# A change to a kernel

A Trainium2 kernel in raw Bass. Each change is traced through the code before it is run; then its result is given, and at the end why.

## The inputs

From the reference program:

~~~python
D_MODEL = 1024
BATCH = 1
SEQ = 512
DEPTH = 1
HEAD_DIM = 64
BRANCH_W = D_MODEL // 4
N_BRANCH = 4
N_HEADS = BRANCH_W // HEAD_DIM
SC_K = 3
SB_BLOCK = 128
SSM_GROUPS = 2
SSM_STATE = 64
SSM_CONV_K = 4
SSM_CHUNK = 256
SSM_CONV_DIM = BRANCH_W + 2 * SSM_GROUPS * SSM_STATE
MOBA_BLOCK = 256
MOBA_TOPK = 3
MOBA_QCHUNK = 128
SEQ_MULTIPLE = 256
FFN_HIDDEN = ((8 * D_MODEL + 3 * 256 - 1) // (3 * 256)) * 256
RMS_EPS = 1e-6
W_A_IN = 3 * BRANCH_W
W_B_IN = 3 * BRANCH_W
W_C_IN = BRANCH_W + SSM_CONV_DIM + N_HEADS
W_D_IN = 3 * BRANCH_W
W_G_IN = N_BRANCH * D_MODEL
IN_SPLITS = [W_A_IN, W_A_IN + W_B_IN, W_A_IN + W_B_IN + W_C_IN,
             W_A_IN + W_B_IN + W_C_IN + W_D_IN]
N_IN = W_A_IN + W_B_IN + W_C_IN + W_D_IN + W_G_IN
CHUNK = 64
EPS = 1e-6
ATT_HEADS = 16
ATT_KV_HEADS = 2
ATT_GROUP = ATT_HEADS // ATT_KV_HEADS
ATT_WIDTH = ATT_HEADS * HEAD_DIM
KV_WIDTH = ATT_KV_HEADS * HEAD_DIM
WINDOW = 128
WINDOW_CHUNKS = WINDOW // CHUNK
ROPE_THETA = 500000.0
def setup_inputs(seed=0):
    out = dict(first_inputs(seed))
    for name, value in second_inputs(seed + 1).items():
        if name != "x":
            out[name + "_2"] = value
    return out
def setup_inputs(seed=0):
    import zlib
    import numpy as np
    out = dict(_drawn_inputs(seed))
    spreads = {}
    factors = {'ssm_conv_b': 4.486,
     'ssm_norm_g': 6.155,
     'norm2_g': 4.616,
     'final_g': 2.75,
     'norm_g_2': 3.039,
     'b_merge_2': 24.563,
     'att_sinks_2': 64.0,
     'sg_b_2': 2.889,
     'sg_ln_g_2': 8.0,
     'sg_ln_b_2': 28.96}
    for name, (base, spread) in spreads.items():
        noise = np.random.default_rng([zlib.crc32(name.encode()), seed]).standard_normal(out[name].shape)
        drawn = base * np.exp(spread * noise) if base else spread * noise
        out[name] = __import__('jax').numpy.asarray(drawn.astype(out[name].dtype))
    for name, factor in factors.items():
        out[name] = (out[name] * factor).astype(out[name].dtype)
    return out
~~~

## The kernel

This version passes the check below. Parts that the changes do not touch are left out, as marked.

~~~python
import numpy as np
import concourse.bass as bass
from concourse import mybir
from contextlib import ExitStack
from dataclasses import dataclass
SEQ, DM = 512, 1024
P = 128
KD = DM // P
TT = SEQ // P
HEADS, DH = 4, 64
BW = HEADS * DH
FFN = 2816
# ... lines 13 to 17 left out
HALF = SEQ // 2
# ... lines 19 to 55 left out
def build_program(nc, x, par, cst1, cst2a, w_in, w_branch, w_o, w_gu, w_down, w_in2, sg_w, sg_b, ln_g,
# ... lines 57 to 62 left out
    with ctx:
# ... lines 64 to 67 left out
        def sem(name):
            if name not in sems:
                sems[name] = ctx.enter_context(nc.semaphore(name))
            return sems[name]
# ... lines 72 to 78 left out
        hh = place("hh", [P, KD, SEQ], 76, f32r)
        hl = place("hl", [P, KD, SEQ], 92, f32r)
# ... lines 81 to 83 left out
        sml = place("sml", [P, 256], 113)
        R = place("R", [P, SEQ], 114)
        Z0 = 116.0
        xtm = place("xtm", [P, TT, DM], Z0)
# ... lines 88 to 117 left out
        sqjunk = place("sqjunk", [P, DM], T0)
# ... lines 119 to 137 left out
        t_sum = [place(f"t_sum{i}", [P, 4, HALF], at) for i, at in enumerate((48, 52, 56, Z0 + 32))]
        t_lo = [place(f"t_lo{i}", [P, 4, HALF], at, f32r) for i, at in enumerate((48, 52, 56, Z0 + 32))]
# ... lines 140 to 148 left out
        lng = place("lng", [P, DM], Z0 + 68)
        lnb = place("lnb", [P, DM], Z0 + 72)
# ... lines 151 to 154 left out
        vg = place("vg", [P, TT, DM], Z0 + 32)
# ... lines 156 to 171 left out
        y2h, y2l = hh, hl
# ... lines 173 to 185 left out
        o_sum = [place(f"o_sum{i}", [P, 4, HALF], Z0 + at) for i, at in enumerate((80, 96, 64))]
        o_lo = [place(f"o_lo{i}", [P, 4, HALF], Z0 + at, f32r) for i, at in enumerate((80, 96, 64))]
        blk_v = [place(f"blk_v{i}", [P, 4, 512], Z0 + 32 + 8 * i) for i in range(2)]
        blk_v_lo = [place(f"blk_v_lo{i}", [P, 4, 512], Z0 + 32 + 8 * i, f32r) for i in range(2)]
        blk_a = [place(f"blk_a{i}", [P, 2, 512], Z0 + at) for i, at in enumerate((92, 100))]
        blk_a_lo = [place(f"blk_a_lo{i}", [P, 2, 512], Z0 + at, f32r) for i, at in enumerate((92, 100))]
# ... lines 192 to 195 left out
        blk_b = [place(f"blk_b{i}", [P, 2, 512], Z0 + at) for i, at in enumerate((64, 68, 90, 94))]
        q_hi = place("q_hi", [P, 4, 512], Z0, f32r)
        x_hi = [place(f"x_hi{i}", [P, 4, 512], Z0 + at, f32r) for i, at in enumerate((84, 72))]
        xr = [place(f"xr{t}", [P, DM], Z0 + 16 + 4 * t) for t in range(4)]
        fg2b = place("fg2b", [P, DM], Z0 + 68)
        sq_junk = place("sq_junk", [P, 512], Z0 + 104)
# ... lines 202 to 212 left out
        ss = sml[:, 0:4]
        rcol = sml[:, 4:8]
        dtv = sml[:, 8:24]
        dta = sml[:, 24:40]
        dts = sml[:, 40:56]
        dts2 = sml[:, 56:72]
        dtq = sml[:, 72:88]
        adt = sml[:, 88:104]
        adt_past = sml[:, 40:52]
        acs = sml[:, 104:120]
        ealog = sml[:, 120:124]
        fgng = sml[:, 124:132]
        mmx = sml[:, 132:136]
        mnm = sml[:, 136:140]
        mls = sml[:, 140:144]
        mrl = sml[:, 144:148]
        wnm = sml[:, 148:156]
        wls = sml[:, 156:164]
        wsum = sml[:, 72:88]
        wmx = sml[:, 8:72].rearrange("p (m h e i) -> p m h e i", m=8, h=2, e=2)
        ln_sum = sml[:, 172:176]
        ln_neg = sml[:, 176:180]
        ln_sq = sml[:, 180:184]
# ... lines 236 to 241 stand in the diff
        M = [mix01[:, 0:512], mix01[:, 512:1024]] + [ctx.enter_context(nc.psum_tensor(f"mix{i}", [P, 512], f32)) for i in (2, 3)]
        SQ0, SQ1, SQ2 = M[0:2], M[0:2], M[2:4]
        TURN = (M[0], M[1], M[2], M[3], G[1], G[2], G[3], M[0])
        STEPS = KD * TT
        W_AT = ((12,), (4, 20), (12,), (4, 20))
        W_END = STEPS + 5
        w_score = mix01[:, :].rearrange("p (h e c) -> p h e c", h=2, e=2)
        def w_min(v):
            return wnm[:, 4 * (v % 2):4 * (v % 2) + 4].rearrange("p (h e) -> p h e", h=2)
        def w_sums(v):
            return wsum[:, 8 * (v % 2):8 * (v % 2) + 8].rearrange("p (h e i) -> p h e i", h=2, e=2)
        def w_total(v):
            return wls[:, 4 * (v % 2):4 * (v % 2) + 4].rearrange("p (h e) -> p h e", h=2)
        def w_from(s):
            return P if s % TT == 0 else 0
# ... lines 257 to 264 left out
        def head_rows(h):
            return slice(64 * (h % 2), 64 * (h % 2) + 64)
# ... lines 267 to 298 left out
        T_END = tiles_before(N_UNITS)
        SEVEN = []
# ... lines 301 to 308 left out
        HIDDEN = [group("hidden", n0 + (0 if f else 2), part - (0 if f else 2)) for f, (n0, part, h0) in enumerate(ffn_units)]
# ... lines 310 to 365 left out
        L_P1, L_P5, L_P2, L_P3, L_P7, L_P6, L_P4 = range(7)
        R2, R3 = n_o2 % 2, (n_o2 + 1) % 2
        whole = lambda t: [t[:, 0:2, :], t[:, 2:4, :]]
        BLOCK = {L_P1: whole(blk_v[0]), L_P5: [a[:, :, :] for a in blk_a], L_P2: whole(wide(raw, R3)), L_P3: whole(wide(raw, R2)),
                 L_P7: whole(blk_v[1]), L_P6: whole(blk_q), L_P4: whole(blk_w[R3])}
        LOW = {L_P1: whole(blk_v_lo[0]), L_P5: [a[:, :, :] for a in blk_a_lo], L_P2: whole(blk_r_lo[R3]), L_P3: whole(blk_r_lo[R2]),
               L_P7: whole(blk_v_lo[1]), L_P6: whole(blk_q_lo), L_P4: whole(wide(wlo, R3))}
        HIGH = {L_P1: x_hi[0], L_P5: wide(whi, R2), L_P2: wide(wlo, R2), L_P3: wide(whi, R3), L_P7: x_hi[1], L_P6: q_hi, L_P4: x_hi[0]}
        HIGH_AT = {i: 5 * len(SEVEN) + 1 + n for n, i in enumerate((L_P1, L_P7, L_P5, L_P2, L_P3, L_P4, L_P6))}
        LOW_AT = {L_P1: ("s3_lo", len(SEVEN) + 1), L_P7: ("s3_lo", len(SEVEN) + 2), L_P2: ("s3_lo", len(SEVEN) + 3), L_P4: ("s3_lo", len(SEVEN) + 4),
                  L_P5: ("s_lo", 3 * len(SEVEN) + 1), L_P3: ("s_lo", 3 * len(SEVEN) + 2), L_P6: ("s_lo", 3 * len(SEVEN) + 3)}
        B1, B2 = M[0:2], M[2:4]
        B3, B4 = [[bank_of(T_END + 2 * i + t) for t in range(2)] for i in range(2)]
        TURN_BANK = B4 + B1
        TURNS = ((2, 0), (2, 1), (0, 0), (0, 1), (1, 0), (1, 1), (3, 0), (3, 1))
        N_SEVEN = len(SEVEN)
        C_END = SEVEN[-1].c0 + sums_of(SEVEN[-1].kind)
        p1_s, p5_s = (lambda t: blk_v[0][:, t, :]), (lambda t: blk_v[0][:, 2 + t, :])
        def kept(m):
            return slice(0, HALF if m < 4 else SEQ)
        K_GROUPS = (slice(0, 2), slice(2, 4))
        def later(ks):
            return slice(4 + ks.start, 4 + ks.stop)
# ... lines 389 to 394 left out
        def _(sp):
# ... lines 396 to 398 left out
            def load(n, src, dst=None):
                sp.dma_start(raw[:, n % 2] if dst is None else dst, src).then_inc(sem(f"raw_in{n % 2}"), 16)
# ... lines 401 to 416 left out
            for n, c in enumerate(a_cols):
                if n >= 1:
                    slot_free(n)
                    if c is None:
                        for i, cv in enumerate((IN_VD, IN_VB)):
# ... lines 422 to 433 left out
            def stream(n0, count, sources):
                with sp.Fori(0, count // 2) as i:
                    for j in range(2):
# ... lines 437 to 441 left out
                        for src, dst in parts:
                            sp.dma_start(dst, src).then_inc(sem(f"raw_in{slot}"), 16)
            def tiles_of(w, c0, k0=0, k=KD, dst=raw, at=0):
                return lambda u, slot: (cols(w, u * UC + c0, UC, k0, k), dst[:, slot, at:at + k])
# ... lines 446 to 451 left out
            for q, br in enumerate(ORDER[:2]):
                for u in range(4):
                    n = n_b0 + 4 * q + u
                    slot_free(n)
                    load(n, cols(w_in, IN_G + br * DM + u * UC, UC))
# ... lines 457 to 465 left out
            for q, br in enumerate(ORDER[2:], 2):
                stream(n_b0 + 4 * q, 4, both(tiles_of(w_in, IN_G + br * DM), tiles_of(w_branch[br], 0, 0, 2, raw_b)))
            stream(n_c0, 4, both(tiles_of(w_o, 0)))
            sp.wait_ge(sem("tile_done"), tiles_before(n_c0))
            for f, (n0, part, h0) in enumerate(ffn_units):
# ... lines 471 to 475 left out
                if f < len(FFN_PARTS) - 1:
# ... lines 477 to 480 left out
                    for i, (k0, side) in enumerate(((0, 0), (0, 1), (4, 1), (4, 0))):
# ... lines 482 to 500 left out
            def stream_pairs(n0, first, second):
                with sp.Fori(0, 4) as p:
                    for j, (w, c0) in enumerate((first, second)):
# ... lines 504 to 513 left out
            for p in range(4):
                for j, c0 in enumerate((I2_Q, I2_ZA)):
# ... lines 516 to 557 left out
            for t, h, done, count in ((2, 0, "out_dve", 1), (2, 1, "out_act", 1), (3, 0, "out_dve", 2), (3, 1, "out_act", 2),
                                      (0, 0, "row_pre", 15), (0, 1, "out_dve", 3), (1, 0, "out_act", 3), (1, 1, "out_dve", 4)):
                sp.wait_ge(sem(done), count)
                sp.dma_start(out[t * P:(t + 1) * P, h * 512:(h + 1) * 512], xr[t][:, h * 512:(h + 1) * 512]).then_inc(sem("o_out"), 16)
            sp.wait_ge(sem("o_out"), 256)
        @block.gpsimd
        def _(pool):
# ... lines 565 to 616 left out
            def seven_group(units, after):
# ... lines 618 to 624 left out
                for u, nx in zip(units, units[1:] + [None]):
                    third_rest(u)
                    if nx:
                        if u.i:
                            pool.wait_ge(sem("c_sum"), u.c0)
# ... lines 630 to 638 left out
            for f, (n0, part, h0) in enumerate(ffn_units):
# ... lines 640 to 646 left out
            def block_rest(i):
                pool.wait_ge(sem("s_hi"), HIGH_AT[i])
                for k in range(4):
                    h, c = k // 2, k % 2
                    last = nc.gpsimd.tensor_tensor(LOW[i][h][:, c, :], BLOCK[i][h][:, c, :], as_f32(HIGH[i][:, k, :]), sub)
# ... lines 652 to 661 left out
            def add_rows(t, h, kept_product, op):
                o = xr[t][:, h * 512:(h + 1) * 512]
# ... lines 664 to 677 left out
            block_rest(L_P4)
            pool.wait_ge(sem("c2_in"), 80)
            for t, h, count in ((1, 0, 2), (0, 0, 2), (2, 1, 4), (3, 1, 6)):
                pool.wait_ge(sem("row_sq"), count)
                o = xr[t][:, h * 512:(h + 1) * 512]
                tt(o, o, fg2b[:, h * 512:(h + 1) * 512], mult).then_inc(sem("row_pre"), 1)
            pool.wait_ge(sem("R2"), 4)
            pool.wait_ge(sem("row_pre"), 12)
            o = xr[0][:, 0:512]
            tt(o, o, rcol[:, 0:1].broadcast_to((P, 512)), mult).then_inc(sem("row_pre"), 1)
# ... lines 688 to 692 left out
        for h in range(HEADS):
            for slots, st in (((25 + 2 * h, 26 + 2 * h, 27 + 2 * h), "mo"), ((34 + 3 * h, 36 + 3 * h, 37 + 3 * h), "st")):
                for i, at in enumerate(slots):
# ... lines 696 to 705 left out
        def _(pe):
            mm = nc.tensor.matmul
            def gemm_fm(T, n, s, xh, xl, kts, col, first, whi_=whi, wlo_=wlo, hooks=None, ready=None):
# ... lines 709 to 716 left out
                for k in range(kts):
# ... lines 718 to 720 left out
                    mm(bank[:, :], w, xh[:, k, :], start=(k == 0), stop=False)
                    mm(bank[:, :], w, xl[:, k, :], start=False, stop=False)
# ... lines 723 to 726 left out
                for k in range(kts):
                    last = mm(bank[:, :], wlo_[:, s, k, col:col + P], xh[:, k, :], start=False, stop=(k == kts - 1))
# ... lines 729 to 731 left out
            def wide_unit(n, half, T0, hook):
                s = n % 2
                for t in range(TT):
                    o, tok = bank_of(T0 + t)[:, :], slice(t * P, (t + 1) * P)
# ... lines 736 to 739 left out
                    for i in range(4):
                        w = whi[:, s, 2 * i:2 * i + 2, :].rearrange("p a c -> p (a c)")
                        mm(o, hh[:, 4 * half + i, tok], w, start=(half == 0 and i == 0), stop=False)
                        mm(o, hl[:, 4 * half + i, tok], w, start=False, stop=False)
                    if t == 0:
                        pe.wait_ge(sem("lo_done"), 2 * n + 2)
                    for i in range(4):
                        w = wlo[:, s, 2 * i:2 * i + 2, :].rearrange("p a c -> p (a c)")
                        last = mm(o, hh[:, 4 * half + i, tok], w, start=False, stop=(half == 1 and i == 3))
# ... lines 749 to 753 left out
            def unit_fm(n, xh=hh, xl=hl, kts=KD, after=None, hooks=None, ready=None):
                for j in range(2):
                    gemm_fm(tiles_before(n) + j, n, n % 2, xh, xl, kts, j * P, j == 0, hooks=None if j else hooks,
# ... lines 757 to 759 left out
            def unit_last_k(n, xh, xl, kts, ready, between=None, between_at=0, hooks=None):
                last_k, s = kts - 1, n % 2
                tiles = [(bank_of(tiles_before(n) + j), j * P) for j in range(2)]
                for j, (bank, col) in enumerate(tiles):
# ... lines 764 to 766 left out
                    for k in range(last_k):
# ... lines 768 to 770 left out
                        mm(bank[:, :], w, xh[:, k, :], start=(k == 0), stop=False)
                        mm(bank[:, :], w, xl[:, k, :], start=False, stop=False)
# ... lines 773 to 775 left out
                    for k in range(last_k):
                        mm(bank[:, :], wlo[:, s, k, col:col + P], xh[:, k, :], start=False, stop=False)
                    if between and j == between_at:
                        between()
                pe.wait_ge(sem(ready[0]), ready[1] + kts)
                for bank, col in tiles:
                    w = whi[:, s, last_k, col:col + P]
                    mm(bank[:, :], w, xh[:, last_k, :], start=False, stop=False)
                    mm(bank[:, :], w, xl[:, last_k, :], start=False, stop=False)
                    mm(bank[:, :], wlo[:, s, last_k, col:col + P], xh[:, last_k, :], start=False, stop=True).then_inc(sem("tile_done"), 1)
# ... lines 786 to 792 left out
            def first_tile():
# ... lines 794 to 806 left out
                for k in range(KD):
# ... lines 808 to 814 left out
                    for i in {KD - 2: range(0, 4), KD - 1: range(4, KD - 1)}.get(k, ()):
                        mm(bank[:, :], wlo[:, 0, i, 0:P], hh[:, i, :], start=False, stop=False)
                    pe.wait_ge(sem("h_lo"), k + 1)
                    mm(bank[:, :], whi[:, 0, k, 0:P], hh[:, k, :], start=(k == 0), stop=False)
                    mm(bank[:, :], whi[:, 0, k, 0:P], hl[:, k, :], start=False, stop=False)
                mm(bank[:, :], wlo[:, 0, KD - 1, 0:P], hh[:, KD - 1, :], start=False, stop=True).then_inc(sem("tile_done"), 1)
# ... lines 821 to 903 left out
            def attend(bank, v, probs, h, done):
                for n, (a, w) in enumerate(REG):
# ... lines 906 to 913 left out
                last.then_inc(sem(done), 1)
# ... lines 915 to 948 left out
            for n in range(N_A):
                def after(j, n=n):
                    if n == 1 and j == 0:
                        pe.wait_ge(sem("c1_in"), 16)
                        pe.wait_ge(sem("x_kept"), KD - 4)
                        pe.wait_ge(sem("rcol"), 1)
                        for t in range(TT):
                            last = nc.tensor.transpose(M[0][:, t * P:(t + 1) * P], rcol[:, t:t + 1].broadcast_to((P, P)), ident)
# ... lines 957 to 960 left out
                elif n == 0:
                    first_tile()
                    gemm_fm(1, 0, 0, hh, hl, KD, P, True)
                else:
                    unit_fm(n, after=after)
            for i in range(N_B):
# ... lines 967 to 969 left out
                for j in range(2):
                    T = tiles_before(n) + 2 * j
                    gemm_fm(T, n, s, hh, hl, KD, j * P, j == 0)
# ... lines 973 to 979 left out
            def seven_products(u, x, ready):
                n, w, T = u.n, u.w, u.T
                left, right = slice(0, HALF), slice(HALF, SEQ)
                x_a12, x_s2, w_a22, w_s4 = (right, left, left, right) if u.kind == "hidden" else (left, right, right, left)
# ... lines 984 to 1003 left out
                else:
                    pe.wait_ge(sem("c_sum"), SEVEN[w - 1].c0 + 1)
# ... lines 1006 to 1015 left out
                product(bank(u, Z)[:, right], S3, 5).then_inc(sem("tile_done"), 1)
                pe.wait_ge(sem("s_lo"), 3 * w + 3)
                product(bank(u, W)[:, w_s4], S4, 2).then_inc(sem("tile_done"), 1)
            def after_seven(u):
                pe.wait_ge(sem("p1_read"), u.w + 1)
                pe.wait_ge(sem("c_sum"), u.c0 + 1)
            def normed(xi, k):
                if xi < 3:
                    kt, tok = ((k, slice(0, HALF)), (k + 4, slice(0, HALF)), (k + 4, slice(HALF, SEQ)))[xi]
                    return hh[:, kt, tok], hl[:, kt, tok]
                return t_hi[:, xi - 3, k, :], t_lo[xi - 3][:, k, :]
            for f, (n0, part, h0) in enumerate(ffn_units):
                if f == 0:
# ... lines 1029 to 1033 left out
                    unit_last_k(n0, hh, hl, KD, ("h_lo", KD), sum_rows)
# ... lines 1035 to 1045 left out
            unit_last_k(n_e0, hh, hl, KD, ("h_lo", 2 * KD))
# ... lines 1047 to 1060 left out
            def w_scores(v):
# ... lines 1062 to 1069 left out
                for e in range(2):
                    for i in range(2):
# ... lines 1072 to 1074 left out
                        for h in range(2):
                            r = slice(64 * h, 64 * h + 64)
# ... lines 1077 to 1112 left out
            for p in range(4):
                n = n_qz + 2 * p
                for u in range(2):
                    for j in range(2):
                        gemm_fm(tiles_before(n + u) + j, n + u, (n + u) % 2, hh, hl, KD, j * P, j == 0,
# ... lines 1118 to 1126 left out
            def normed_2(xi, k):
                if xi < 3:
                    kt, tok = ((k, slice(0, HALF)), (k + 4, slice(0, HALF)), (k + 4, slice(HALF, SEQ)))[xi]
                    return hh[:, kt, tok], hl[:, kt, tok]
                if xi == 6:
                    return hh[:, k, HALF:], hl[:, k, HALF:]
# ... lines 1133 to 1148 left out
                seven_products(u, normed_2, made if u.first else {})
                if second_of(u)[0] == "u":
                    mixing(second_of(u)[1])
            after_seven(SECOND[-1])
            pe.wait_ge(sem("sg_lo"), KD)
            for p in range(4):
                unit_fm(n_gs + 4 + p, sgh, sgl)
            def turn_input(i):
                t, h = TURNS[i]
                if i < 2:
                    pe.wait_ge(sem("tile_free"), T_END)
                elif i < 4:
                    pe.wait_ge(sem("p1_read"), N_SEVEN + i - 1)
                else:
                    pe.wait_ge(sem("o_copied"), i - 3)
# ... lines 1164 to 1173 stand in the diff
                        mm(banks[t][:, :], xl[:, k, tok], high[:, k, :], start=False, stop=False)
                    if t == 0:
                        pe.wait_ge(sem(LOW_AT[i][0]), LOW_AT[i][1])
                    for k in range(4):
                        last = mm(banks[t][:, :], xh[:, k, tok], LOW[i][k // 2][:, k % 2, :], start=False, stop=(k == 3))
# ... lines 1179 to 1184 stand in the diff
            pe.wait_ge(sem("y2_lo"), 4)
            last_product(L_P1, B1, hh[:, 0:4, left], hl[:, 0:4, left])
            turn_pair(0)()
            pe.wait_ge(sem("t_lo"), 13)
            last_product(L_P5, B2, u_hi[:, 0], o_lo[0], turn_pair(2))
            turn_pair(4)()
            pe.wait_ge(sem("y2_lo"), KD)
            last_product(L_P2, B3, hh[:, 4:8, left], hl[:, 4:8, left], turn_pair(6))
            pe.wait_ge(sem("o_copied"), 6)
            last_product(L_P3, B4, hh[:, 4:8, right], hl[:, 4:8, right])
            pe.wait_ge(sem("t_lo"), 19)
            pe.wait_ge(sem("o_copied"), 8)
            last_product(L_P7, B1, u_hi[:, 2], o_lo[2])
# ... lines 1198 to 1204 stand in the diff
            def split(n, i=0):
                if n >= N_UNITS:
                    return
                act.wait_ge(sem(f"raw_in{n % 2}"), 32 * i + raw_count(n))
                if n in FIRST_HALF:
                    act.wait_ge(sem("half_done"), FIRST_HALF.index(n) + 1)
                elif n >= 2:
                    act.wait_ge(sem("tile_done"), 4 * i + tiles_before(n - 1))
                s = n % 2
                a = lambda t: t[:, s].rearrange("p k c -> p (k c)")
                if n_b0 <= n < n_c0:
                    fn(a(whi_b), a(raw_b), ACT.Copy)
                fn(a(whi), a(raw), ACT.Copy).then_inc(sem("hi_done"), 1)
            links = [0]
            def link(ins):
                links[0] += 1
                ins.then_inc(sem("act_link"), 1)
                act.wait_ge(sem("act_link"), links[0])
            def rsqrt(dst, mean_of, n):
                link(fn(dst, mean_of, ACT.Ln, scale=1.0 / n, bias=pcol("eps", 0)))
                return fn(dst, dst, ACT.Exp, scale=-0.5)
            def sigmoid(dst, src, scale=1.0):
                return fn(dst, src, ACT.Tanh, scale=scale)
# ... lines 1228 to 1231 left out
            for m in range(KD):
# ... lines 1233 to 1237 left out
                fn(hh[:, m, :], TURN[m][:, :], ACT.Copy, scale=pcol("g1", m)).then_inc(sem("h_hi"), 1)
# ... lines 1239 to 1244 left out
            for t in range(TT):
                if t >= 1:
                    act.wait_ge(sem("ss"), t)
                fn(sqjunk[:, :], xtm[:, t, :], ACT.Square, accum_out=ss[:, t:t + 1]).then_inc(sem("ss"), 1)
            act.wait_ge(sem("ss"), TT)
            rsqrt(rcol, ss, DM).then_inc(sem("rcol"), 1)
            fn(ealog, pcol("alog", 0, 4), ACT.Exp).then_inc(sem("rcol"), 1)
            act.preload_act_table_set(EXP_TANH)
            def st_dtT():
                act.wait_ge(sem("dt_abs"), 1)
                fn(dta, dta, ACT.Exp, scale=-1.0).then_inc(sem("dt_exp"), 1)
# ... lines 1256 to 1262 left out
            def st_mh1(h):
                act.wait_ge(sem("seg"), h + 1)
                fn(dec[:, :], dec[:, :], ACT.Exp).then_inc(sem("decay"), 1)
# ... lines 1266 to 1272 left out
            def st_mo1(h):
# ... lines 1274 to 1276 left out
                for c in range(TT):
                    b, o = QBANK[c]
                    a, w = QREG[c]
                    last = fn(mp[:, a:a + w], M[b][:, o:o + w], ACT.Exp, bias=mnm[:, c:c + 1], accum_out=mls[:, c:c + 1])
# ... lines 1281 to 1290 left out
            def out_hi(bank, done, dst, name, h):
                act.wait_ge(sem(done), h + 1)
                for part, acc in halves(bank, dst[head_rows(h), h // 2, :]):
# ... lines 1294 to 1297 left out
            def st_st1(h):
# ... lines 1299 to 1308 left out
                fn(stl[:, :], stl[:, :], ACT.Exp, scale=-1.0).then_inc(sem("st_act"), 1)
                act.wait_ge(sem("st_act"), 4 * h + 2)
                fn(stl[:, :], stl[:, :], ACT.Ln, bias=1.0).then_inc(sem("st_act"), 1)
                act.preload_act_table_set(EXP_TANH)
                act.wait_ge(sem("st_vec"), 3 * h + 3)
                fn(stl[:, :], stl[:, :], ACT.Exp).then_inc(sem("st_act"), 1)
# ... lines 1315 to 1328 left out
            def st_mh2(h):
                if h % 2:
                    act.wait_ge(sem("y_mid"), h // 2 + 1)
                    fn(msqh[:, h // 2, :], sz[:, h // 2, :], ACT.Square).then_inc(sem("y_sq"), 1)
                    fn(msq[:, h // 2, :], sz[:, h // 2, :], ACT.Square).then_inc(sem("y_sq"), 1)
# ... lines 1334 to 1354 left out
            for i in range(N_B):
                n = n_b0 + i
                for j in range(2):
# ... lines 1358 to 1362 left out
                    if i // 4 == 3:
                        m = t - 24
                        act.wait_ge(sem("m_sum"), m + 1)
                        fn(mh[:, m, :], merged[:, m, :], ACT.Copy, scale=0.5).then_inc(sem("m_hi"), 1)
                    run_mix(stages, 24 + t)
            for p in range(4):
                for j in range(2):
# ... lines 1370 to 1375 left out
                    fn(hh[:, m, :], xT[:, m, :], ACT.Copy, scale=pcol("g2", m)).then_inc(sem("h_hi"), 1)
                    fn(SQ0[m % 2][:, :], xT[:, m, :], ACT.Square).then_inc(sem("sq12"), 1)
                    fn(hn[:, m, :], xT[:, m, :], ACT.Copy, scale=pcol("g2", m)).then_inc(sem("hn"), 1)
# ... lines 1379 to 1381 left out
            rsqrt(R[:, :], M[0][:, :], DM).then_inc(sem("R2"), 1)
# ... lines 1383 to 1424 left out
            def first_product(u):
                act.wait_ge(sem("part_ps"), 5 * u.w + 1)
                if u.w:
                    act.wait_ge(sem("c_sum"), SEVEN[u.w - 1].c0 + 1)
                dst = p1_t if u.kind == "hidden" else p1_u
                fn(dst[:, :], bank(u, Y)[:, 0:HALF], ACT.Copy).then_inc(sem("p1_read"), 1)
# ... lines 1431 to 1464 left out
            def gate_silu(u):
                act.wait_ge(sem("c_sum"), u.c0 + 3)
# ... lines 1467 to 1471 left out
            for f, (n0, part, h0) in enumerate(ffn_units):
# ... lines 1473 to 1494 left out
                for m in range(KD):
# ... lines 1496 to 1499 left out
                    fn(hh[:, m, :], xT[:, m, :], ACT.Copy, scale=fgng[:, m:m + 1]).then_inc(sem("h_hi"), 1)
                    if m % 2 and m < KD - 1:
                        split(n + 2)
                    fn(SQ1[m % 2][:, :], xT[:, m, :], ACT.Square)
                    fn(SQ2[m % 2][:, :], xT[:, m, :], ACT.Square, scale=pcol("fg", m)).then_inc(sem("sq12"), 1)
# ... lines 1505 to 1507 left out
            link(fn(r1[:, :], M[0][:, :], ACT.Ln, scale=1.0 / DM, bias=pcol("eps", 0)))
            fn(r2[:, :], r1[:, :], ACT.Exp, scale=-1.0).then_inc(sem("rms12"), 1)
            act.wait_ge(sem("rms12"), 1)
            fn(r1[:, :], r1[:, :], ACT.Exp, scale=-0.5).then_inc(sem("rms12"), 1)
            act.wait_ge(sem("n3_var"), 1)
            rsqrt(r2[:, :], r2[:, :], DM).then_inc(sem("rms12"), 1)
# ... lines 1514 to 1520 left out
            def w_exp(v):
                act.wait_ge(sem("w_nm"), v + 1)
                for e in range(2):
# ... lines 1524 to 1526 left out
                    for h in range(2):
                        last = fn(wp[:, s % 3, h, w_from(s):], w_score[:, h, e, w_from(s):], ACT.Exp,
                                  bias=w_min(v)[:, h, e:e + 1], accum_out=w_sums(v)[:, h, e, 0:1])
                last.then_inc(sem("w_read"), 1)
                for h in range(2):
                    last = fn(w_sums(v)[:, h, :, 1], w_min(v)[:, h, :], ACT.Exp, bias=pcol("sink", 2 * (v // 2) + h))
# ... lines 1533 to 1581 left out
            for t in range(TT):
                act.wait_ge(sem("tile_free"), tiles_before(n_vs + 4))
                fn(vg[:, t, :], vg[:, t, :], ACT.Gelu, accum_out=ln_sum[:, t:t + 1]).then_inc(sem("vs_act"), 1)
            act.wait_ge(sem("ln_var"), 1)
            for t in range(TT):
                if t:
                    act.wait_ge(sem("vs_act"), TT + t)
                fn(mix01[:, :], vg[:, t, :], ACT.Square, bias=ln_neg[:, t:t + 1], accum_out=ln_sq[:, t:t + 1]).then_inc(sem("vs_act"), 1)
# ... lines 1590 to 1602 left out
            for high, src in zip(quadrants(hh), quadrants(hn2)):
                fn(high, src, ACT.Copy).then_inc(sem("t_hi"), 1)
# ... lines 1605 to 1614 left out
            def second_act(u):
                kind, p = second_of(u)
                for j in range(2):
# ... lines 1618 to 1622 left out
                    else:
                        g = tiles2(out_of(u))[:, j, :]
                        fn(g, g, ACT.Sigmoid, bias=pcol("bm", (8 if kind == "g" else 0) + 2 * p + j)).then_inc(sem("gm_act"), 1)
# ... lines 1626 to 1637 left out
            def keep_input(i):
                t, h = TURNS[i]
                act.wait_ge(sem("o_ps"), i + 1)
                fn(xr[t][:, h * 512:(h + 1) * 512], TURN_BANK[i % 4][:, :], ACT.Copy).then_inc(sem("o_copied"), 1)
            def block_high(i):
                for h in range(2):
                    last = fn(HIGH[i][:, 2 * h:2 * h + 2, :], BLOCK[i][h], ACT.Copy)
                last.then_inc(sem("s_hi"), 1)
            def first_high(g):
                act.wait_ge(sem("t_made"), 7 + g)
                fn(u_hi[:, 0, 2 * g:2 * g + 2], o_sum[0][:, 2 * g:2 * g + 2], ACT.Copy).then_inc(sem("t_hi"), 1)
            def sum_highs(g):
                ks = K_GROUPS[g]
                act.wait_ge(sem("t_made"), 9 + g)
                fn(u_hi[:, 1, ks], o_sum[1][:, ks], ACT.Copy).then_inc(sem("t_hi"), 1)
                fn(u_hi[:, 2, ks], o_sum[2][:, ks], ACT.Copy).then_inc(sem("t_hi"), 1)
                fn(y2h[:, ks, HALF:], y2[:, ks, HALF:], ACT.Copy).then_inc(sem("t_hi"), 1)
            def keep_product(done, dst, banks, t):
                act.wait_ge(sem("last_ps"), done)
                fn(dst(t), banks[t][:, :], ACT.Copy).then_inc(sem("p1_read"), 1)
            squares = [0]
            def square_row(t, h, done):
                act.wait_ge(sem("c_sum"), C_END + done)
                if squares[0]:
# ... lines 1662 to 1667 stand in the diff
                link(fn(rcol[:, t:t + 1], row_sq[:, t, h:h + 1], ACT.Ln, scale=1.0 / DM, bias=row_b[:, t:t + 1]))
                fn(rcol[:, t:t + 1], rcol[:, t:t + 1], ACT.Exp, scale=-0.5).then_inc(sem("R2"), 1)
            def row_out(t, h, root, pre):
                act.wait_ge(sem("R2"), root)
                act.wait_ge(sem("row_pre"), pre)
                o = xr[t][:, h * 512:(h + 1) * 512]
                fn(o, o, ACT.Copy, scale=rcol[:, t:t + 1]).then_inc(sem("out_act"), 1)
            split(n_gs + 5)
            act.wait_ge(sem("wT_in"), 176)
            act.wait_ge(sem("c_sum"), C_END)
            block_high(L_P1)
            y2_high(0)
            y2_high(1)
            split(n_gs + 6)
            first_high(0)
# ... lines 1683 to 1703 left out
            act.wait_ge(sem(f"raw_in{R2}"), raw_count(n_o2))
# ... lines 1705 to 1711 left out
            keep_input(5)
            act.wait_ge(sem("wT_in"), 240)
            block_high(L_P4)
            keep_input(6)
            keep_input(7)
            block_high(L_P6)
            square_row(0, 0, 1)
            square_row(1, 0, 2)
            square_row(2, 0, 9)
            square_row(2, 1, 10)
            row_root(2, 1)
            square_row(3, 0, 12)
            square_row(3, 1, 13)
            row_root(3, 1)
            row_out(2, 1, 2, 13)
# ... lines 1727 to 1734 stand in the diff
            v = nc.vector
            tt, ts, stt = v.tensor_tensor, v.tensor_scalar, v.scalar_tensor_tensor
            links = [0]
            def link(ins):
                links[0] += 1
                ins.then_inc(sem("dve_link"), 1)
                dve.wait_ge(sem("dve_link"), links[0])
            def tile_ready(T):
                dve.wait_ge(sem("tile_done"), T + 1)
            def scaled(T, dst, scale=None):
                tile_ready(T)
                if scale is None:
                    ins = tt(dst, bank_of(T)[:, :], R[:, :], ALU.mult)
                else:
                    ins = stt(out=dst, in0=bank_of(T)[:, :], scalar=scale, in1=R[:, :], op0=ALU.mult, op1=ALU.mult)
                ins.then_inc(sem("tile_free"), 1)
                dve.wait_ge(sem("tile_free"), T + 1)
            def scaled_tm(T, dsts, w):
                tile_ready(T)
                for i, (t, dst) in enumerate(dsts):
                    last = ts(dst, G[T % 4][:, i * w:(i + 1) * w], rcol[:, t:t + 1], None, ALU.mult)
# ... lines 1756 to 1759 left out
            for m in range(KD):
                dve.wait_ge(sem("h_hi"), m + 1)
                stt(out=hl[:, m, :], in0=TURN[m][:, :], scalar=pcol("g1", m), in1=as_f32(hh[:, m, :]),
# ... lines 1763 to 1777 left out
            def conv_a(f):
                link(tt(cbuf[:, f, 2:], cbuf[:, f, 2:], xa[:, f, :], ALU.mult))
                link(ts(xa[:, f, :], cbuf[:, f, 0:SEQ], pcol("ca", f), None, ALU.mult))
                for k in (1, 2):
                    link(stt(out=xa[:, f, :], in0=cbuf[:, f, k:k + SEQ], scalar=pcol("ca", 2 * k + f), in1=xa[:, f, :],
                             op0=ALU.mult, op1=ALU.add))
                tt(xa[:, f, :], xa[:, f, :], bgate[:, f, :], ALU.mult).then_inc(sem("ya"), 1)
            def silu_out(i, dst, val):
                dve.wait_ge(sem("sig"), i + 1)
                stt(out=dst, in0=etmp[:, :], scalar=1.0, in1=val, op0=ALU.add, op1=ALU.mult).then_inc(sem("silu"), 1)
            conv_dst = [xs[:, 0, :], xs[:, 1, :], bm[:, :], cm[:, :]]
            def conv_c(f):
                d = conv_dst[f]
                link(ts(d, xbuf[:, f, 0:SEQ], half_c[:, f:f + 1], half_c[:, 16 + f:17 + f], ALU.mult, ALU.add))
                for k in (1, 2, 3):
                    last = stt(out=d, in0=xbuf[:, f, k:k + SEQ], scalar=half_c[:, 4 * k + f:4 * k + f + 1], in1=d, op0=ALU.mult, op1=ALU.add)
# ... lines 1794 to 1799 left out
            def st_dtT():
# ... lines 1801 to 1813 left out
                for d in (15, 13, 11, 9, 7, 5, 3):
                    link(stt(out=dtq, in0=dtq, scalar=1.0 / d, in1=dts2, op0=ALU.add, op1=ALU.mult))
                link(stt(out=dtq, in0=dtq, scalar=1.0, in1=dts, op0=ALU.add, op1=ALU.mult))
                link(ts(dtv, dtv, 0.0, None, ALU.max))
                link(stt(out=dtv, in0=dtq, scalar=2.0, in1=dtv, op0=ALU.mult, op1=ALU.add))
                dve.wait_ge(sem("rcol"), 2)
                stt(out=adt.rearrange("p (t h) -> p t h", h=HEADS), in0=dtv.rearrange("p (t h) -> p t h", h=HEADS), scalar=-1.0,
# ... lines 1821 to 1846 left out
            def st_mh1(h):
# ... lines 1848 to 1852 left out
                for n, (a, w) in enumerate(REG):
# ... lines 1854 to 1860 left out
            def st_mh2(h):
# ... lines 1862 to 1864 left out
                for part, acc in halves(M[0], xs[r, f, :]):
                    last = stt(out=part, in0=part, scalar=prm[r, PAR["dsk"][0] + f:PAR["dsk"][0] + f + 1], in1=acc, op0=ALU.mult, op1=ALU.add)
# ... lines 1867 to 1874 left out
            def st_mn(g):
                dve.wait_ge(sem("yrstd"), g + 1)
                stt(out=sz[:, g, :], in0=sz[:, g, :], scalar=pcol("ng", g), in1=mrs[:, g, :], op0=ALU.mult, op1=ALU.mult)\
# ... lines 1878 to 1900 left out
            def out_lo(hi_name, dst_h, dst_l, name, h):
# ... lines 1902 to 1904 left out
                for (low, acc), (high, _) in zip(halves(M[3], dst_l[r, f, :]), his):
                    last = tt(low, acc, high, ALU.subtract)
# ... lines 1907 to 1972 left out
            for i in range(N_B):
                n, br = n_b0 + i, i // 4
                for j in range(2):
# ... lines 1976 to 1981 left out
                    if br == 0:
                        stt(out=merged[:, m, :], in0=g, scalar=1.0, in1=G[(T + 1) % 4][:, :], op0=ALU.add, op1=ALU.mult)\
                            .then_inc(sem("tile_free"), 1)
                    else:
                        stt(out=g, in0=g, scalar=1.0, in1=G[(T + 1) % 4][:, :], op0=ALU.add, op1=ALU.mult)\
# ... lines 1987 to 1989 left out
                        if br == 3:
                            last.then_inc(sem("m_sum"), 1)
                            for mm_ in ([m - 1] if m else []) + ([m] if m == KD - 1 else []):
                                dve.wait_ge(sem("m_hi"), mm_ + 1)
                                stt(out=ml[:, mm_, :], in0=merged[:, mm_, :], scalar=0.5, in1=as_f32(mh[:, mm_, :]),
# ... lines 1995 to 2007 left out
            for m in range(KD):
                add_residual(tiles_before(n_c0) + m, m)
                dve.wait_ge(sem("h_hi"), KD + m + 1)
                stt(out=hl[:, m, :], in0=xT[:, m, :], scalar=pcol("g2", m), in1=as_f32(hh[:, m, :]),
# ... lines 2012 to 2032 left out
            dve.wait_ge(sem("R2"), 1)
# ... lines 2034 to 2061 left out
            def scaled_sums(u):
                dve.wait_ge(sem("tile_free"), u.T + 2)
                tt(gate_of(u), gate_of(u), R[:, :], ALU.mult).then_inc(sem("c_sum"), 1)
# ... lines 2065 to 2070 left out
            def seven_group(units, after_1, after_2, held, after_3=lambda u: None):
                if units is not HIDDEN[0]:
                    sum_rest(units[0], S2)
                for u, nx in zip(units, units[1:] + [None]):
# ... lines 2075 to 2095 left out
                    tt(pair(U2, 5 + at) if hidden else pair2(o, V2), halves_of(bank(u, X)[:, :]),
                       (p1_t if hidden else p1_u)[:, :].unsqueeze(1).broadcast_to((P, 2, HALF)), ALU.add).then_inc(sem("c_sum"), 1)
                    if nx:
                        sum_rest(nx, S2)
                    dve.wait_ge(sem("c_sum"), u.c0 + 1)
                    dve.wait_ge(sem("tile_done"), u.T + 1)
                    tt(sev[:, U3, :] if hidden else parts2[:, V3, :], bank(u, Z)[:, HALF:], sev[:, U2, :] if hidden else parts2[:, V2, :],
                       ALU.add).then_inc(sem("c_sum"), 1)
                    dve.wait_ge(sem("c_sum"), u.c0 + 2)
# ... lines 2105 to 2118 left out
            for f, (n0, part, h0) in enumerate(ffn_units):
# ... lines 2120 to 2132 left out
                if f < len(FFN_PARTS) - 1:
                    def block_sum(m):
                        dst, src = ((2, 1), (1, 0), (0, 2), (3, 0))[m]
# ... lines 2136 to 2140 left out
                        tt(blk_b[dst][:, :, :], blk_b[dst][:, :, :], blk_b[src][:, :, :], ALU.add).then_inc(sem("o2_sum"), 1)
# ... lines 2142 to 2151 left out
                def second_sums(done, first=True, second=True):
                    if first:
                        dve.wait_ge(sem("sq12"), KD + done + 1)
                        accumulate(acc1, SQ1, done, KD + 2 * done)
                    if second:
                        accumulate(acc2, SQ2, done, KD + 2 * done)
                for m in range(KD):
# ... lines 2159 to 2162 left out
                    stt(out=hl[:, m, :], in0=xT[:, m, :], scalar=fgng[:, m:m + 1], in1=as_f32(hh[:, m, :]),
# ... lines 2164 to 2182 left out
            stt(out=key_s[:, :], in0=G[T % 4][:, :], scalar=DH ** -0.5, in1=cs2[:, 1, :], op0=ALU.mult, op1=ALU.mult)\
                .then_inc(sem("key_s"), 1)
            for kv in range(2):
                for half in range(2):
                    r = slice(64 * kv, 64 * kv + 64)
                    last = stt(out=k2[64 * half:64 * half + 64, kv, :], in0=G[T % 4][r, :], scalar=DH ** -0.5, in1=cs2[r, 0, :],
# ... lines 2189 to 2193 left out
            v.tensor_copy(rcol, M[2][:, :].rearrange("p (t c) -> p t c", t=TT)[:, :, 0]).then_inc(sem("rcol_read"), 1)
# ... lines 2195 to 2238 left out
            def w_slot(between=None):
# ... lines 2240 to 2243 left out
                if between:
                    between()
# ... lines 2246 to 2253 left out
            def gate_attention(p):
                for m in (2 * p, 2 * p + 1):
                    dve.wait_ge(sem("za_e"), m + 1)
                    stt(out=za_tile(m), in0=za_e[:, m % 2, :], scalar=1.0, in1=za_tile(m), op0=ALU.add, op1=ALU.mult)\
                        .then_inc(sem("za"), 1)
                dve.wait_ge(sem("za"), 2 * p + 2)
            for p in range(4):
# ... lines 2261 to 2277 left out
                def scale_x(j):
                    m = 2 * p + j
                    stt(out=xT[:, m, :], in0=xT[:, m, :], scalar=pcol("fg", m), in1=r1[:, :], op0=ALU.mult, op1=ALU.mult)\
# ... lines 2281 to 2306 left out
            for p in range(4):
                n = n_vs + p
                for t in range(TT):
                    if p % 2:
                        T = tiles_before(n - 1) + t
                        tile_ready(T)
                        ts(vg[:, t, p // 2 * 512:p // 2 * 512 + 512], bank_of(T)[:, :], rcol[:, t:t + 1], None, ALU.mult)\
# ... lines 2314 to 2320 left out
            def layer_norm_means():
                dve.wait_ge(sem("vs_act"), TT)
                ts(ln_neg, ln_sum, -1.0 / DM, None, ALU.mult).then_inc(sem("ln_var"), 1)
            def layer_norm_roots():
                dve.wait_ge(sem("vs_act"), 2 * TT)
                link(ts(lrs, ln_sq, 1.0 / DM, EPS, ALU.mult, ALU.add))
                v.reciprocal(lrs, lrs).then_inc(sem("ln_var"), 1)
            def layer_norm_first(t):
                dve.wait_ge(sem("ln_rs"), 1)
                link(stt(out=vg[:, t, :], in0=vg[:, t, :], scalar=ln_neg[:, t:t + 1], in1=lng[:, :], op0=ALU.add, op1=ALU.mult))
            def layer_norm_second(t):
                stt(out=vg[:, t, :], in0=vg[:, t, :], scalar=lrs[:, t:t + 1], in1=lnb[:, :], op0=ALU.mult, op1=ALU.add)\
                    .then_inc(sem("vb_ready"), 1)
            def normed_input():
                for k in range(KD):
                    if k == 4:
                        layer_norm_means()
                    last = stt(out=hn2[:, k, :], in0=xT[:, k, :], scalar=pcol("ng2", k), in1=r2[:, :], op0=ALU.mult, op1=ALU.mult)
# ... lines 2339 to 2350 left out
            def split_rest(i):
                dve.wait_ge(sem("t_hi"), i + 8)
                tt(quadrants(hl)[i], quadrants(hn2)[i], as_f32(quadrants(hh)[i]), ALU.subtract).then_inc(sem("t_lo"), 1)
# ... lines 2354 to 2431 left out
            def block_rest(i):
                dve.wait_ge(sem("s_hi"), HIGH_AT[i])
                for h in range(2):
                    last = tt(LOW[i][h], BLOCK[i][h], as_f32(HIGH[i][:, 2 * h:2 * h + 2, :]), ALU.subtract)
                last.then_inc(sem("s_lo"), 1)
            def first_sum(g):
                ks = slice(2 * g, 2 * g + 2)
                dve.wait_ge(sem("y2_sum"), ks.stop)
                tt(o_sum[0][:, ks], y2[:, ks, HALF:], y2[:, ks, 0:HALF], ALU.subtract).then_inc(sem("t_made"), 1)
            def first_rest(g):
                ks = slice(2 * g, 2 * g + 2)
# ... lines 2443 to 2469 left out
            def half_of(t, h):
                return xr[t][:, h * 512:(h + 1) * 512]
            def combine(dst, a, b, op, done):
                dve.wait_ge(sem("last_ps"), done)
                tt(dst, a, b, op).then_inc(sem("c_sum"), 1)
            def first_squares(rows, count):
                dve.wait_ge(sem("row_sq"), count)
                ts(row_b[:, rows], row_sq[:, rows, 0], 1.0 / DM, EPS, ALU.mult, ALU.add).then_inc(sem("row_b"), 1)
            def row_out(t, h, root):
                dve.wait_ge(sem("R2"), root)
                o = half_of(t, h)
                stt(out=o, in0=o, scalar=rcol[:, t:t + 1], in1=fg2b[:, h * 512:(h + 1) * 512], op0=ALU.mult, op1=ALU.mult)\
                    .then_inc(sem("out_dve"), 1)
            for t in range(2):
                dve.wait_ge(sem("row_pre"), 5 + t)
                combine(half_of(t, 0), B3[t][:, :], half_of(t, 0), ALU.add, 5 + t)
            for t in range(2):
                if t:
                    dve.wait_ge(sem("row_pre"), 9)
                combine(half_of(2 + t, 0), B4[t][:, :], half_of(2 + t, 0), ALU.add, 7 + t)
            first_squares(slice(0, 2), 2)
            for t in range(2):
                if t:
                    dve.wait_ge(sem("row_pre"), 10)
                combine(half_of(2 + t, 1), half_of(2 + t, 1), B1[t][:, :], ALU.subtract, 9 + t)
                combine(half_of(t, 1), half_of(t, 1), B1[t][:, :], ALU.subtract, 9 + t)
            dve.wait_ge(sem("c_sum"), C_END + 8)
            for t in range(2):
                combine(half_of(2 + t, 0), half_of(2 + t, 0), B2[t][:, :], ALU.subtract, 11 + t)
                combine(half_of(2 + t, 1), half_of(2 + t, 1), B2[t][:, :], ALU.add, 11 + t)
                combine(half_of(t, 1), half_of(t, 1), B2[t][:, :], ALU.add, 11 + t)
                first_squares(slice(2 + t, 3 + t), 3 + 2 * t)
            dve.wait_ge(sem("c2_in"), 80)
            row_out(2, 0, 2)
# ... lines 2504 to 2510 stand in the diff
    i = np.arange(P)
    f = np.float32
    cst1 = np.concatenate([np.eye(P, dtype=f), (i[:, None] <= i[None, :]).astype(f), np.ones((P, P), f),
                           np.where(i[None, :] >= i[:, None], f(NEG), f(0)).astype(f),
                           np.where(i[None, :] > i[:, None], f(NEG), f(0)).astype(f)], 1)
    half = 8
    inv = f(500000.0) ** (-(np.arange(half, dtype=f) * f(2.0)) / f(16))
    ang = np.arange(SEQ, dtype=f)[None, :] * inv[:, None].astype(f)
    cos, sin = np.ones((64, SEQ), f), np.zeros((64, SEQ), f)
    cos[0:8] = cos[8:16] = np.cos(ang)
    sin[0:8], sin[8:16] = np.sin(ang), -np.sin(ang)
    cst2a = np.concatenate([np.tile(cos, (2, 1)), np.tile(sin, (2, 1))], 1)
    return cst1, cst2a
def kernel(x, norm1_g, w_in, conv_a_w, ssm_conv_w, ssm_conv_b, ssm_dt_bias, ssm_a_log, ssm_d, ssm_norm_g, w_branch,
           w_o, norm2_g, w_gate_up, w_down, final_g, norm_g_2, w_in_2, b_merge_2, att_sinks_2, sg_w_2, sg_b_2,
# ... lines 2526 to 2534 left out
        np.full((P, 1), EPS, np.float32)], axis=1))
# ... lines 2536 to 2547 left out
    out = nc.dram_tensor("out", (SEQ, DM), mybir.dt.float32, kind="ExternalOutput").ap()
    build_program(nc, *ins, out)
    r = run_bass_kernel_spmd(nc, [arrays], core_ids=[0])
    return np.asarray(r.results[0]["out"]).reshape(1, SEQ, DM)
~~~

## The check

Each version is built for the chip and then run in the instruction-level simulator with its race detector on. The run must end, and the outputs must be finite and agree with the reference within bounds. A version can fail by a data race, a semaphore race, a deadlock, NaN or inf, wrong values, a read of memory that it has not written, or a refusal by the build. The simulator fills memory that was never written with NaN and refuses most reads of bytes that still belong to an earlier tile.

## Change 1, to the kernel above

~~~diff
--- before.py
+++ after.py
@@ -236,6 +236,7 @@
         lrs = sml[:, 228:232]
         row_sq = sml[:, 172:180].rearrange("p (t h) -> p t h", h=2)
         row_b = sml[:, 180:184]
+        row_sq2 = sml[:, 184:186]
         half_c = sml[:, 232:252]
         G = [ctx.enter_context(nc.psum_tensor(f"gemm{i}", [P, 512], f32)) for i in range(4)]
         mix01 = ctx.enter_context(nc.psum_tensor("mix01", [P, 1024], f32))
@@ -1164,10 +1165,10 @@
                 for c in range(4):
                     last = nc.tensor.transpose(TURN_BANK[i % 4][:, c * P:(c + 1) * P], xT[:, 4 * h + c, t * P:(t + 1) * P], ident)
                 last.then_inc(sem("o_ps"), 1)
-            def last_product(i, banks, xh, xl, between=None):
+            def last_product(i, banks, xh, xl, between=None, tiles=2):
                 high = HIGH[i]
                 pe.wait_ge(sem("s_hi"), HIGH_AT[i])
-                for t in range(2):
+                for t in range(tiles):
                     tok = slice(t * P, (t + 1) * P)
                     for k in range(4):
                         mm(banks[t][:, :], xh[:, k, tok], high[:, k, :], start=(k == 0), stop=False)
@@ -1179,6 +1180,16 @@
                     last.then_inc(sem("last_ps"), 1)
                     if t == 0 and between:
                         between()
+            def last_tile(i, banks, xh, xl):
+                tok, high = slice(P, 2 * P), HIGH[i]
+                for n, c in enumerate((slice(0, 256), slice(256, 512))):
+                    dst = banks[n][:, 0:256]
+                    for k in range(4):
+                        mm(dst, xh[:, k, tok], high[:, k, c], start=(k == 0), stop=False)
+                        mm(dst, xl[:, k, tok], high[:, k, c], start=False, stop=False)
+                    for k in range(4):
+                        last = mm(dst, xh[:, k, tok], LOW[i][k // 2][:, k % 2, c], start=False, stop=(k == 3))
+                    last.then_inc(sem("last_ps"), 1)
             def turn_pair(i):
                 return lambda: (turn_input(i), turn_input(i + 1))
             left, right = slice(0, HALF), slice(HALF, SEQ)
@@ -1198,7 +1209,9 @@
             pe.wait_ge(sem("p1_read"), N_SEVEN + 4)
             last_product(L_P6, B2, u_hi[:, 1], o_lo[1])
             pe.wait_ge(sem("c_sum"), C_END + 2)
-            last_product(L_P4, B3, hh[:, 0:4, right], hl[:, 0:4, right])
+            last_product(L_P4, B3, hh[:, 0:4, right], hl[:, 0:4, right], tiles=1)
+            pe.wait_ge(sem("c_sum"), C_END + 4)
+            last_tile(L_P4, (B3[1], B4[1]), hh[:, 0:4, right], hl[:, 0:4, right])
         @block.scalar
         def _(act):
             fn = nc.scalar.activation
@@ -1662,6 +1675,11 @@
                     act.wait_ge(sem("row_sq"), squares[0])
                 squares[0] += 1
                 fn(sq_junk[:, :], xr[t][:, h * 512:(h + 1) * 512], ACT.Square, accum_out=row_sq[:, t, h:h + 1]).then_inc(sem("row_sq"), 1)
+            def square_half(n, done):
+                act.wait_ge(sem("c_sum"), C_END + done)
+                act.wait_ge(sem("row_sq"), squares[0])
+                squares[0] += 1
+                fn(sq_junk[:, 0:256], xr[1][:, 256 + 256 * n:512 + 256 * n], ACT.Square, accum_out=row_sq2[:, n - 1:n]).then_inc(sem("row_sq"), 1)
             def row_root(t, h):
                 act.wait_ge(sem("row_b"), 1 if t < 2 else t)
                 act.wait_ge(sem("row_sq"), squares[0])
@@ -1727,8 +1745,12 @@
             square_row(0, 1, 15)
             row_root(0, 1)
             row_out(3, 1, 3, 14)
-            square_row(1, 1, 16)
-            row_root(1, 1)
+            square_half(1, 16)
+            square_half(2, 17)
+            act.wait_ge(sem("row_b"), 4)
+            act.wait_ge(sem("row_sq"), squares[0])
+            link(fn(rcol[:, 1:2], row_sq2[:, 1:2], ACT.Ln, scale=1.0 / DM, bias=row_b[:, 1:2]))
+            fn(rcol[:, 1:2], rcol[:, 1:2], ACT.Exp, scale=-0.5).then_inc(sem("R2"), 1)
             row_out(1, 0, 5, 11)
         @block.vector
         def _(dve):
@@ -2504,7 +2526,11 @@
             dve.wait_ge(sem("c_sum"), C_END + 14)
             combine(half_of(0, 1), B3[0][:, :], half_of(0, 1), ALU.add, 13)
             row_out(3, 0, 3)
-            combine(half_of(1, 1), B3[1][:, :], half_of(1, 1), ALU.add, 14)
+            combine(xr[1][:, 512:768], B3[1][:, 0:256], xr[1][:, 512:768], ALU.add, 14)
+            combine(xr[1][:, 768:], B4[1][:, 0:256], xr[1][:, 768:], ALU.add, 15)
+            dve.wait_ge(sem("row_sq"), 8)
+            stt(out=row_b[:, 1:2], in0=row_sq2[:, 0:1], scalar=1.0 / DM, in1=row_b[:, 1:2], op0=ALU.mult, op1=ALU.add)\
+                .then_inc(sem("row_b"), 1)
             row_out(0, 1, 4)
             row_out(1, 1, 5)
 def constants():
~~~

### Trace

1. Hunks in diff order.
 - A name `row_sq2 = sml[:, 184:186]` is added, two fp32 columns.
 - `last_product` gains `tiles=2`, which is its loop count.
 - `last_tile` is new: two 256-column products into `banks[n][:, 0:256]`, each incrementing `last_ps`.
 - The L_P4 call becomes `tiles=1`, then a wait `c_sum >= C_END + 4`, then `last_tile` with `(B3[1], B4[1])`.
 - ACT gains `square_half(n, done)`, which writes `sq_junk[:, 0:256]` and `row_sq2`, and increments `row_sq`.
 - The ACT tail replaces `square_row(1, 1, 16)` and `row_root(1, 1)` by two half squares, a `row_b >= 4` wait, a Ln and an Exp.
 - DVE replaces one combine on `B3[1]` by two on 256 columns each, then adds an `stt` on `row_b[:, 1:2]`.

2. Does `row_sq2` overlap a live name? The printed slices of `sml` near it are `ln_sq` 180:184 (also `row_b`), `lrs` 228:232 and `half_c` 232:252. The printed list from `ss` to `half_c` names nothing in 184:228, and `sml` is 256 wide. Lines 202 to 212 are left out. By the printed names the columns are free, and both are written by `accum_out` before any read.

3. PE counts of `last_ps`. P1 gives 1, 2; P5 3, 4; P2 5, 6; P3 7, 8; P7 9, 10; P6 11, 12. L_P4 with `tiles=1` gives 13, and `last_tile` gives 14 and 15. DVE waits 13 for `B3[0]`, 14 for `B3[1]`, 15 for `B4[1]`. The counts match, and the TensorE page of the Trainium skill states that matmuls complete in program order.

4. Are the reused banks drained before PE overwrites them? DVE combines on `c_sum` past `C_END` run: 1 is (0,0) from `B3[0]`, 2 is (1,0) from `B3[1]`, 3 is (2,0) from `B4[0]`, 4 is (3,0) from `B4[1]`. The wait `C_END + 2` covers both B3 banks. The wait `C_END + 4` covers `B4[1]`, the new destination. `B4[1]` is also `TURN_BANK[1]`, used for turns 1 and 5; `pe.wait_ge(sem("o_copied"), 6)` stands before L_P3, so its copies were over by then.

5. Bank conflict while the second half runs: DVE reads `B3[1][:, 0:256]` after count 14, while PE writes `B4[1]`. `B3, B4` come from `bank_of(T_END + 2 * i + t)`, so tiles T_END+1 and T_END+3. The body of `bank_of` is left out; `G[T % 4]` is what `scaled_tm` and the gate lines use for tiles, which makes these two different banks. Had both halves shared a bank, PE and DVE would have collided; the code uses two.

6. Accumulation: in each half the k = 0 matmul has `start=True`, then 3 more high-by-high, 4 with `xl`, 4 with `LOW`, the last with `stop=True`. Each bank holds just one group, so the whole-bank clearing of bits harms nothing; old data in columns 256:512 is not read again. Shapes: `xh[:, k, 128:256]` lies within the 256 columns of `right`; `high[:, k, c]` is [128, 256] of `x_hi[0]`; `LOW[i][k // 2][:, k % 2, c]` picks k = 0, 1 from the first half and 2, 3 from the second, as before. The output is 256 fp32, half a bank.

7. Are the low parts ready? `last_product` with `tiles=1` still runs `t == 0`, which waits on `LOW_AT[L_P4]`, before `last_tile` on the same queue. The high wait is at its head. Both inputs are covered.

8. Can the new PE wait close a cycle? `C_END + 4` needs `last_ps` 8 and `row_pre` 9. On Pool, the four multiplies after `block_rest(L_P4)` must raise `row_pre` to 11 through 14, since ACT waits 11 for (1,0), 13 and 14 for (2,1) and (3,1). So 1 to 10 are issued before `block_rest(L_P4)`, whose increment PE has already needed. No wait of theirs on `last_ps` 13 or later is printed. No cycle there.

9. `c_sum` continued: 5 (2,1), 6 (0,1), 7 (3,1), 8 (1,1); then per t three each: 9 (2,0), 10 (2,1), 11 (0,1), 12 (3,0), 13 (3,1), 14 (1,1). The combine on `B3[0]` is 15, the new ones 16 and 17. `square_half(1, 16)` reads `xr[1][:, 512:768]`, `square_half(2, 17)` reads 768:1024. These are the ranges that combines 16 and 17 write. The DVE wait on `C_END + 14` orders combine 14's write before both in-place reads.

10. `row_sq` counts: squares (0,0), (1,0), (2,0), (2,1), (3,0), (3,1), (0,1) make 7. The halves make 8 and 9; each waits for the preceding count, so `sq_junk` is not overwritten early. DVE waits 8, reached when half 1 has written `row_sq2[:, 0:1]`. ACT's `squares[0]` wait before the Ln is 9, covering `row_sq2[:, 1:2]`.

11. Is the in-place `stt` on `row_b[:, 1:2]` a same-engine read without a wait? The first write is `first_squares(slice(0, 2), 2)`, raising `row_b` to 1. ACT's `row_root(2, 1)` waits `row_b >= 2`, and ACT raises `row_sq` to 8 afterwards, which DVE waits for. The chain DVE to ACT to DVE orders it. ACT's only earlier use of row t < 2 is `row_root(0, 1)` on column 0, so column 1 has no stray reader.

12. `row_b` increments: 1, 2, 3 by `first_squares`, 4 by the `stt`. ACT waits 4 before Ln. Arithmetic: `row_b[1]` is sq(1,0)/DM + EPS, plus first half/DM; the Ln adds `row_sq2[:, 1:2]`/DM. The root then covers all 1024 columns once, with EPS once.

13. Deadlock at the tail: DVE waits `row_sq` 8 after issuing combines 16 and 17; ACT's half 1 needs 16 only. ACT before that needs `row_pre` 14 and R2 3, not the new increments. ACT's Ln needs `row_b` 4, which needs `row_sq` 8. Then R2 reaches 5, freeing DVE `row_out(1, 1, 5)` and ACT `row_out(1, 0, 5, 11)`. R2 4 comes from `row_root(0, 1)` ahead of these. `out_dve` still ends at 4. Everything advances.

14. `rcol[:, 1:2]` is written by Ln through `link`, then Exp, with the same semaphore discipline. `row_out(1, 1, 5)` rewrites `xr[1]` only after R2 5, which follows ACT's `row_sq` 9 wait; no square still reads it. Operands: the `stt` has two fp32 SBUF inputs from partition 0 and an immediate, which VectorE takes; each new combine has only one PSUM input.

15. Weighing: no fault was found. The riskiest new access is PE's write to `B4[1]` in `last_tile`, closed by `pe.wait_ge(sem("c_sum"), C_END + 4)`; second is the `row_b` update, closed by `dve.wait_ge(sem("row_sq"), 8)` and ACT's `row_b` wait. What remains open is `bank_of` and any unseen use of `sml` columns 184:186. The forecast is that the version passes.

Verdict before the run: it passes the check (chance of passing: 90 in 100).

### Result

The version passed the check. It also gave the right result on a Trainium2 chip.

## Why change 1 passed

A near version failed with a data race:

~~~text
PsumBankConflict: PSUM bank conflict (core 0): DVE READ(gemm3) and the earlier PE WRITE(gemm3) both use PSUM bank 3, partitions 0-31, and nothing orders them: the earlier instruction is PE instruction #7287 and engine DVE is only synchronized with PE instructions through #7275.
Prior Instruction I-10136 :  PE Matmult out=[dt.float32@gemm3_set+256:[[512, 128], [1, 256]]] in=[dt.float32r@wlo_51_set+1792:[[4096, 128], [1, 256]], dt.float32r@hh_56_set+1920:[[4096, 128], [1, 128]]] start_tensor_calc=False stop_tensor_calc=True tile_size=(128, 128) tile_position=(0, 0)  update:S[last_ps]++1
[cut]
~~~

From that version to this one:

~~~diff
--- before.py
+++ after.py
@@ -1181,12 +1181,13 @@
                     if t == 0 and between:
                         between()
-            def last_tile(i, dst, xh, xl):
+            def last_tile(i, banks, xh, xl):
                 tok, high = slice(P, 2 * P), HIGH[i]
-                for c in (slice(0, 256), slice(256, 512)):
+                for n, c in enumerate((slice(0, 256), slice(256, 512))):
+                    dst = banks[n][:, 0:256]
                     for k in range(4):
-                        mm(dst[:, c], xh[:, k, tok], high[:, k, c], start=(k == 0), stop=False)
-                        mm(dst[:, c], xl[:, k, tok], high[:, k, c], start=False, stop=False)
+                        mm(dst, xh[:, k, tok], high[:, k, c], start=(k == 0), stop=False)
+                        mm(dst, xl[:, k, tok], high[:, k, c], start=False, stop=False)
                     for k in range(4):
-                        last = mm(dst[:, c], xh[:, k, tok], LOW[i][k // 2][:, k % 2, c], start=False, stop=(k == 3))
+                        last = mm(dst, xh[:, k, tok], LOW[i][k // 2][:, k % 2, c], start=False, stop=(k == 3))
                     last.then_inc(sem("last_ps"), 1)
             def turn_pair(i):
@@ -1210,5 +1211,6 @@
             pe.wait_ge(sem("c_sum"), C_END + 2)
             last_product(L_P4, B3, hh[:, 0:4, right], hl[:, 0:4, right], tiles=1)
-            last_tile(L_P4, B3[1], hh[:, 0:4, right], hl[:, 0:4, right])
+            pe.wait_ge(sem("c_sum"), C_END + 4)
+            last_tile(L_P4, (B3[1], B4[1]), hh[:, 0:4, right], hl[:, 0:4, right])
         @block.scalar
         def _(act):
@@ -2526,5 +2528,5 @@
             row_out(3, 0, 3)
             combine(xr[1][:, 512:768], B3[1][:, 0:256], xr[1][:, 512:768], ALU.add, 14)
-            combine(xr[1][:, 768:], B3[1][:, 256:], xr[1][:, 768:], ALU.add, 15)
+            combine(xr[1][:, 768:], B4[1][:, 0:256], xr[1][:, 768:], ALU.add, 15)
             dve.wait_ge(sem("row_sq"), 8)
             stt(out=row_b[:, 1:2], in0=row_sq2[:, 0:1], scalar=1.0 / DM, in1=row_b[:, 1:2], op0=ALU.mult, op1=ALU.add)\
~~~

The risky place is the last tile of L_P4, cut into two 256-column products so that DVE can drain the first while PE computes the second. This holds because the halves go to different banks: `dst = banks[n][:, 0:256]` with `(B3[1], B4[1])`. DVE's combine at `last_ps` 14 reads `B3[1]` while PE writes `B4[1]`. The new destination is free because of `pe.wait_ge(sem("c_sum"), C_END + 4)`: the fourth combine is the one that drains `B4[1]`.

The near version passed `B3[1]` alone and wrote `dst[:, c]`. Its message names a PE write to `gemm3_set+256` of 256 columns that increments `last_ps`: the last matmul of the second half. The conflicting DVE read of gemm3 is likely the combine on `B3[1][:, 0:256]` at count 14, since DVE is synchronized only through #7275 and the write is #7287. The distance of 12 equals one half's 4 + 4 + 4 matmuls.

The deciding rule is in the PSUM page of the Trainium skill and in the message: two engines must not touch one bank and quadrant at once, even at disjoint columns.

The trace in hindsight. The forecast was right. Step 5 decided it, with step 4 for the reuse of `B4[1]`; step 5 also named the near version's fault. Step 5 rested on the unprinted body of `bank_of`, and step 8 inferred Pool's order partly from left-out lines. The pass settles these for the simulator. The message puts the old `B3[1]` in gemm3, and the pass shows that `B4[1]` is free of that conflict. The chip run gave the right result.

To carry over. When a PSUM tile is split so that one engine drains a part while PE fills the rest, check that the parts lie in different banks (or at least different quadrants), and that PE waits for the last reader of the bank it borrows.
